# A change to a kernel

A Trainium2 kernel in raw Bass. Each change is traced through the code before it is run; then its result is given, and at the end why.

## The inputs

From the reference program:

~~~python
D_MODEL = 1024
BATCH = 1
SEQ = 256
DEPTH = 2
DEC_BATCH = 1
DEC_SEQ = 512
PAST_LEN = 128
GRID_W = 64
N_MIXERS = 2
EXPAND = 2
BRANCH_WIDTH = EXPAND * D_MODEL
SSD_HEAD_DIM = 64
SSD_HEADS = BRANCH_WIDTH // SSD_HEAD_DIM
SSD_GROUPS = 4
SSD_STATE = 128
SSD_CONV = 5
SSD_CHUNK = 128
SSD_CONV_DIM = BRANCH_WIDTH + 2 * SSD_GROUPS * SSD_STATE
NA_HEAD_DIM = 64
NA_HEADS = BRANCH_WIDTH // NA_HEAD_DIM
NA_KH = 8
NA_KW = 16
MEM_TOKENS = 256
MEM_HEADS = 4
MEM_HEAD_DIM = D_MODEL // MEM_HEADS
MEM_WIDTH = MEM_HEADS * MEM_HEAD_DIM
MIX_WIDTH = BRANCH_WIDTH + MEM_WIDTH
SSD_IN = MIX_WIDTH + SSD_CONV_DIM + 2 * SSD_HEADS + MEM_WIDTH
NA_IN = MIX_WIDTH + 3 * BRANCH_WIDTH + MEM_WIDTH
N_SSD_LAYERS = (DEPTH + 1) // 2
N_NA_LAYERS = DEPTH // 2
EPS = 1e-6
kernel_name = 'hybrid_ssd_natten_memory_encoder'
_drawn_inputs = setup_inputs
def setup_inputs(seed: int = 0) -> dict:
    key = jax.random.key(seed)
    ks = jax.random.split(key, 20)
    f32 = jnp.float32
    def nrm(k, shape, scale):
        return jax.random.normal(k, shape, f32) * scale
    def dt_bias(k):
        dt = jnp.exp(jax.random.uniform(k, (N_SSD_LAYERS, SSD_HEADS), f32,
                                        np.log(1e-3), np.log(1e-1)))
        return dt + jnp.log(-jnp.expm1(-dt))
    def a_log(k):
        return jnp.log(jax.random.uniform(k, (N_SSD_LAYERS, SSD_HEADS), f32, 1.0, 16.0))
    return {
        'x_prompt': nrm(ks[0], (BATCH, SEQ, D_MODEL), 1.0),
        'x_sample': nrm(ks[1], (DEC_BATCH, DEC_SEQ, D_MODEL), 1.0),
        'mem_prompt': nrm(ks[2], (BATCH, MEM_TOKENS, D_MODEL), 1.0),
        'mem_sample': nrm(ks[3], (DEC_BATCH, MEM_TOKENS, D_MODEL), 1.0),
        'pre_g': 1.0 + nrm(ks[4], (DEPTH, D_MODEL), 0.02),
        'post_g': 1.0 + nrm(ks[5], (DEPTH, D_MODEL), 0.02),
        'mem_g': 1.0 + nrm(ks[6], (DEPTH, D_MODEL), 0.02),
        'w_mem_kv': nrm(ks[7], (DEPTH, D_MODEL, 2 * MEM_WIDTH), D_MODEL ** -0.5),
        'w_out': nrm(ks[8], (DEPTH, MIX_WIDTH, D_MODEL), MIX_WIDTH ** -0.5),
        'ssd_w_in': nrm(ks[9], (N_SSD_LAYERS, D_MODEL, SSD_IN), D_MODEL ** -0.5),
        'ssd_conv_w': nrm(ks[10], (N_SSD_LAYERS, SSD_CONV, SSD_CONV_DIM), SSD_CONV ** -0.5),
        'ssd_conv_b': nrm(ks[11], (N_SSD_LAYERS, SSD_CONV_DIM), 0.02),
        'ssd_dt_bias_f': dt_bias(ks[12]),
        'ssd_dt_bias_b': dt_bias(ks[13]),
        'ssd_a_log_f': a_log(ks[14]),
        'ssd_a_log_b': a_log(ks[15]),
        'ssd_d': 1.0 + nrm(ks[16], (N_SSD_LAYERS, SSD_HEADS), 0.02),
        'ssd_norm_g': 1.0 + nrm(ks[17], (N_SSD_LAYERS, BRANCH_WIDTH), 0.02),
        'na_w_in': nrm(ks[18], (N_NA_LAYERS, D_MODEL, NA_IN), D_MODEL ** -0.5),
        'na_rpb': nrm(ks[19], (N_NA_LAYERS, NA_HEADS, 2 * NA_KH - 1, 2 * NA_KW - 1), 0.1),
    }
def setup_inputs(seed=0):
    import zlib
    import numpy as np
    out = dict(_drawn_inputs(seed))
    spreads = {}
    factors = {'mem_g': 8.0, 'ssd_d': 14.027, 'ssd_norm_g': 8.413, 'na_rpb': 22.668}
    for name, (base, spread) in spreads.items():
        noise = np.random.default_rng([zlib.crc32(name.encode()), seed]).standard_normal(out[name].shape)
        drawn = base * np.exp(spread * noise) if base else spread * noise
        out[name] = jnp.asarray(drawn.astype(out[name].dtype))
    for name, factor in factors.items():
        out[name] = (out[name] * factor).astype(out[name].dtype)
    return out
~~~

## The kernel

This version passes the check below. Parts that the changes do not touch are left out, as marked.

~~~python
from contextlib import ExitStack
import concourse.bass as bass
from concourse import mybir
P = 128
D = 1024
KC = D // P
NP_, NS = 256, 512
T = NP_ + NS
NT = T // P
MIX = 3072
INNER = 2048
CONV = 3072
HEADS = 32
PAIRS = HEADS // 2
# ... lines 15 to 22 left out
N_Q, N_K, N_V, N_QM = MIX, MIX + INNER, MIX + 2 * INNER, MIX + 3 * INNER
class Count:
    def __init__(self, start=0):
        self.base, self.k, self.start, self.per = 0, start, start, None
    def enter(self, i, per):
        self.at, self.per, self.base = self.k, per, i * per
    def leave(self, trips):
        assert self.k - self.at == self.per, (self.k - self.at, self.per)
        self.k, self.base = self.at + self.per * trips, 0
    def next(self):
        self.k += 1
    @property
    def value(self):
        return self.base + self.k
class Chain:
    def __init__(self, eng, sem, start=0):
        self.eng, self.sem, self.n = eng, sem, Count(start)
    def add(self, ins):
        ins.then_inc(self.sem, 1)
        self.n.next()
        return self.n.value
    def wait(self, value=None):
        self.eng.wait_ge(self.sem, self.n.value if value is None else value)
# ... lines 46 to 48 left out
def encoder_kernel(nc, x_prompt, x_sample, mem_prompt, mem_sample, pre_g, post_g, mem_g, w_mem_kv, w_out,
# ... lines 50 to 52 left out
    with ctx:
        ctx.enter_context(nc.allow_non_contiguous_dma(reason="small constants"))
        def sb(name, shape, dt=F32):
            return ctx.enter_context(nc.sbuf_tensor(name, shape, dt))
        def sem(name):
            return ctx.enter_context(nc.semaphore(name))
        Hh, Hl = sb("Hh", [P, KC, T], F32R), sb("Hl", [P, KC, T], F32R)
        Wraw = sb("Wraw", [P, 2, 1024])
        Wh, Wl = sb("Wh", [P, 2, 1024], F32R), sb("Wl", [P, 2, 1024], F32R)
        Mh, Ml = sb("Mh", [P, 2, T], F32R), sb("Ml", [P, 2, T], F32R)
        acc = sb("acc", [P, NT, D])
        ident, mask_u, mask_l, ones = (sb(n, [P, P]) for n in ("ident", "mask_u", "mask_l", "ones"))
        eps = sb("eps", [P, 1])
# ... lines 66 to 68 left out
        bank = [ctx.enter_context(nc.psum_tensor(f"bank{i}", [P, 512], F32)) for i in range(8)]
        DB, A = bank[0:2], bank[2:8]
# ... lines 71 to 88 left out
        x1_dram = dram("x1_dram", [T, D])
# ... lines 90 to 94 left out
        raw_landed = [sem("raw_landed0"), sem("raw_landed1")]
        w_ready, unit_done = sem("w_ready"), sem("unit_done")
        half_done, dense_free = sem("half_done"), sem("dense_free")
        out_done, out_added = sem("out_done"), sem("out_added")
        mix_ready = sem("mix_ready")
        passed = sem("passed")
        dve_c, act_c, pool_c = sem("dve_c"), sem("act_c"), sem("pool_c")
        U = {k: Count() for k in ("sp", "pool", "pe", "act", "dve")}
        HF, HD = ({k: Count() for k in ("pe", "act", "dve")} for _ in range(2))
        OF, OD = ({k: Count() for k in ("pe", "dve", "sp")} for _ in range(2))
        MX = {k: Count() for k in ("pe", "dve")}
        CH = {"dve": Count(), "act": Count(), "pool": Count()}
# ... lines 107 to 110 left out
        def load_unit(sp, src, dims):
            s = U["sp"].k % 2
            dst = Wraw[:, s, :].rearrange("p (k c) -> p k c", k=dims)
            sp.wait_ge(w_ready, U["sp"].value + 1)
            settle(sp)
            sp.dma_start(dst, src).then_inc(raw_landed[s], 16)
            U["sp"].next()
        def load_f(sp, w, col):
            load_unit(sp, w.rearrange("(k p) c -> p k c", p=P)[:, :, col], KC)
        def load_out(sp, layer, rows):
            w = w_out[layer, rows, :].rearrange("(k p) c -> p k c", p=P)
            for h in range(2):
                load_unit(sp, w[:, :, h * 512:(h + 1) * 512], 2)
        def split_unit(pool):
            u, c = U["pool"], CH["pool"]
            s = u.k % 2
            pool.wait_ge(raw_landed[s], u.base * 8 + 16 * (u.k // 2 + 1))
            pool.wait_ge(unit_done, u.value + 1)
            settle(pool)
            pool.tensor_scalar(Wh[:, s, :], Wraw[:, s, :], 1.0, 1.0, ALU.mult, ALU.mult).then_inc(pool_c, 1)
            c.next()
            pool.wait_ge(pool_c, c.value)
            pool.tensor_tensor(Wl[:, s, :], Wraw[:, s, :], Wh[:, s, :].bitcast(F32), ALU.subtract)\
                .then_inc(w_ready, 1)
            u.next()
        def settle(eng):
            eng.sem_inc(passed, 1)
        def pe_dense(pe, spans=SPAN, units=1, H=None):
# ... lines 139 to 141 left out
            pe.wait_ge(w_ready, u.value + 3)
            wh = Wh[:, s, :].rearrange("p (k c) -> p k c", k=KC)
            wl = Wl[:, s, :].rearrange("p (k c) -> p k c", k=KC)
            for t0, t1 in spans:
                pe.wait_ge(dense_free, h.value + 1)
                for k in range(KC):
                    for i, (w, x) in enumerate(((wh, hh), (wh, hl), (wl, hh))):
                        mm = pe.matmul(DB[h.k % 2][:, 0:t1 - t0], w[:, k, :], x[:, k, t0:t1],
                                       start=(k == 0 and i == 0), stop=(k == KC - 1 and i == 2))
                h.next()
                if t1 == spans[-1][1]:
                    mm.then_inc(unit_done, units)
                else:
                    mm.then_inc(half_done, 1)
                    hd.next()
            for _ in range(units):
                u.next()
        def act_take(act, fns, units=1):
            u, h, hd = U["act"], HF["act"], HD["act"]
            for n, fn in enumerate(fns):
                if n < len(fns) - 1:
                    act.wait_ge(half_done, hd.value + 1)
                    hd.next()
                else:
                    for _ in range(units):
                        u.next()
                    act.wait_ge(unit_done, u.value + 2)
                fn(DB[h.k % 2]).then_inc(dense_free, 1)
                h.next()
        def take_spans(act, dst, func=ACT.Copy, scale=1.0):
            act_take(act, [lambda b: act.activation(dst[:, 0:NP_], b[:, 0:NP_], func, scale=scale),
                           lambda b: act.activation(dst[:, NP_:T], b[:, 0:NS], func, scale=scale)])
        def pe_out(pe):
            u, o, od, m = U["pe"], OF["pe"], OD["pe"], MX["pe"]
            m.next()
            pe.wait_ge(mix_ready, m.value)
            for half in range(2):
                s = u.k % 2
                pe.wait_ge(w_ready, u.value + 3)
                wh = Wh[:, s, :].rearrange("p (k c) -> p k c", k=2)
                wl = Wl[:, s, :].rearrange("p (k c) -> p k c", k=2)
                for i in range(NT):
                    pe.wait_ge(out_added, o.value + 1)
                    for k in range(2):
                        for j, (x, w) in enumerate(((Mh, wh), (Ml, wh), (Mh, wl))):
                            mm = pe.matmul(A[4 + o.k % 2][:, :], x[:, k, i * P:(i + 1) * P], w[:, k, :],
                                           start=(k == 0 and j == 0), stop=(k == 1 and j == 2))
                    o.next()
                    if i < NT - 1:
                        mm.then_inc(out_done, 1)
                        od.next()
# ... lines 193 to 201 stand in the diff
                    if i < NT - 1:
                        od.next()
                        dve.wait_ge(out_done, od.value)
                    else:
                        dve.wait_ge(unit_done, u.value + 2)
                    dve.tensor_tensor(dst, A[4 + o.k % 2][:, :], dst, ALU.add).then_inc(out_added, 1)
                    o.next()
        def loop(eng, trips, counts):
            class L:
                def __enter__(s):
                    s.l = eng.Fori(0, trips)
                    i = s.l.__enter__()
                    for c, per in counts:
                        c.enter(i, per)
                    return i
                def __exit__(s, *a):
                    r = s.l.__exit__(*a)
                    if a[0] is None:
                        for c, _ in counts:
                            c.leave(trips)
                    return r
            return L()
        def setup():
            with nc.Block() as block:
                @block.gpsimd
                def _(pool):
                    c = chain(pool, "pool")
                    pool.sem_inc(w_ready, 2)
                    c.add(pool.memset(ident[:, :], 0.0))
                    c.add(pool.memset(mask_u[:, :], 1.0))
                    c.add(pool.memset(mask_l[:, :], 1.0))
                    c.add(pool.memset(ones[:, :], 1.0))
                    c.link(pool.memset(eps[:, :], EPS))
                    c.add(pool.affine_select(out=ident[:, :], in_=ident[:, :], compare_op=ALU.not_equal, fill=1.0,
                                             base=0, pattern=[[-1, P]], channel_multiplier=1))
                    c.add(pool.affine_select(out=mask_u[:, :], in_=mask_u[:, :], compare_op=ALU.is_ge, fill=0.0,
                                             base=0, pattern=[[1, P]], channel_multiplier=-1))
                    c.link(pool.affine_select(out=mask_l[:, :], in_=mask_l[:, :], compare_op=ALU.is_ge, fill=0.0,
                                              base=0, pattern=[[-1, P]], channel_multiplier=1))
                @block.tensor
                def _(pe):
                    pe.sem_inc(unit_done, 2)
# ... lines 244 to 247 left out
                def _(dve):
                    dve.sem_inc(out_added, 2)
        class Norm:
            def __init__(self, name, tiles, gain, where, xn, small, H=None):
                self.tiles, self.gain, self.where, self.xn, self.H = tiles, gain, where, xn, H or (Hh, Hl)
                self.ss, self.sd, self.r = small
                self.sums, self.roots, self.normed, self.turned, self.hi, self.lo = (
                    sem(f"{name}_{x}") for x in ("sums", "roots", "normed", "turned", "hi", "lo"))
            def act_sums(self, act, junk, ready=None, then=None):
                n = len(self.tiles)
                for i, x in enumerate(self.tiles):
# ... lines 259 to 262 left out
                    act.activation(junk, x, ACT.Square, accum_out=self.ss[:, i:i + 1]).then_inc(self.sums, 1)
# ... lines 264 to 268 left out
            def act_turned(self, act, i):
                for half in range(2):
                    act.wait_ge(self.turned, 2 * i + half + 1)
                    k = slice(4 * half, 4 * half + 4)
                    act.activation(self.where(self.H[0], k, i), self.src(i, half), ACT.Copy).then_inc(self.hi, 1)
# ... lines 274 to 282 left out
            def dve_normed(self, dve, i):
                if i >= 2:
                    dve.wait_ge(self.turned, 2 * (i - 1))
                dve.scalar_tensor_tensor(self.xn[i % 2], self.tiles[i], self.r[:, i:i + 1], self.gain,
                                         ALU.mult, ALU.mult).then_inc(self.normed, 1)
            def dve_low(self, dve, i):
                for half in range(2):
                    k = slice(4 * half, 4 * half + 4)
                    dve.wait_ge(self.hi, 2 * i + half + 1)
                    dve.tensor_tensor(self.where(self.H[1], k, i), self.src(i, half),
                                      self.where(self.H[0], k, i).bitcast(F32), ALU.subtract).then_inc(self.lo, 1)
            def pe(self, pe, i):
                pe.wait_ge(self.normed, i + 1)
                for half in range(2):
                    if 2 * i + half >= 4:
                        pe.wait_ge(self.lo, 2 * i + half - 3)
# ... lines 299 to 316 left out
        def memory_phase(phase, L):
            w_in = (ssd_w_in if L == 0 else na_w_in)[0]
# ... lines 319 to 323 left out
            gain = r(D)
# ... lines 325 to 331 left out
            qm, zm, pT, gated = (heads.enter_context(nc.sbuf_tensor(f"{x}{L}", [P, 2, T], F32))[:, :, :]
# ... lines 333 to 335 left out
            mem_landed = [sem(f"{n}mem_landed{i}") for i in range(2)]
            x_landed = [sem(f"{n}x_landed{i}") for i in range(2)]
            gain_landed = sem(n + "gain_landed")
            v_turned, v_taken, scored, max_ready, prob_ready, prob_normed = (
                sem(n + x) for x in ("v_turned", "v_taken", "scored", "max_ready", "prob_ready", "prob_normed"))
            p_turned, pT_ready, mixed, gate_ready, hi_ready = (
                sem(n + x) for x in ("p_turned", "pT_ready", "mixed", "gate_ready", "hi_ready"))
            stored = sem(n + "stored")
# ... lines 344 to 367 left out
            with heads, nc.Block() as block:
                @block.sync
                def _(sp):
# ... lines 371 to 373 left out
                    sp.dma_start(gain, mem_g[L:L + 1, :].broadcast_to([P, D])).then_inc(gain_landed, 16)
# ... lines 375 to 379 left out
                    for u in range(16):
                        if u == 2:
                            sp.wait_ge(mem_norm.normed, 4)
                            sp.dma_start(gain, pre_g[L:L + 1, :].broadcast_to([P, D])).then_inc(gain_landed, 16)
# ... lines 384 to 398 left out
                    if L == 0:
                        sp.wait_ge(out_added, OF["sp"].value + 2)
                        sp.dma_start(macc_dram.rearrange("(i p) c -> p i c", p=P), acc[:, :, :])\
                            .then_inc(stored, 16)
                        sp.wait_ge(stored, 16)
# ... lines 404 to 409 left out
                def _(act):
# ... lines 411 to 432 left out
                    for h in range(4):
                        if h:
                            act.wait_ge(gate_ready, 3 * h)
                            if h > 1:
                                act.wait_ge(unit_done, out_unit(h - 2))
                            act.activation(Mh[:, :, :], gated, ACT.Copy).then_inc(hi_ready, 1)
                        for s in range(2):
                            take_spans(act, zm[:, s, :], ACT.Silu)
                        for t in range(NT):
                            if t % 2 == 0:
                                act.wait_ge(max_ready, h * 3 + t // 2 + 1)
                            act.activation(prob[:, t, :], A[t // 2][:, (t % 2) * 256:(t % 2 + 1) * 256], ACT.Exp,
                                           bias=nmax[:, t:t + 1], accum_out=psum_[:, t:t + 1])\
# ... lines 446 to 583 left out
        def ssd_phase(phase):
            w_in = ssd_w_in[0]
# ... lines 586 to 595 left out
            seg, low, dec = r(NT, 2, P), r(NT, 2, P), r(NT, 2, P)
            z, y, sq = r(T), r(T), r(T)
            prev = r(2, 4, P)
# ... lines 599 to 603 left out
            sd = btok[:, 0, 0:NT]
# ... lines 605 to 626 left out
            LAST = PAIRS - 1
# ... lines 628 to 650 left out
            with nc.Block() as block:
# ... lines 652 to 749 left out
                def _(act):
# ... lines 751 to 753 left out
                    act_take(act, [lambda b: act.activation(dx[0:64, 0:NP_], b[0:64, 0:NP_], ACT.Identity,
                                                            bias=dtb[0:64, 0:1]),
                                   lambda b: act.activation(dx[0:64, NP_:T], b[0:64, 0:NS], ACT.Identity,
                                                            bias=dtb[0:64, 0:1])])
# ... lines 758 to 764 left out
                    def take_raw(j, m):
# ... lines 766 to 768 left out
                        def part(at, to, w):
                            def take(b):
                                act.activation(raw[:, s, at:at + w], b[:, 0:w], ACT.Copy)
                                return act.activation(conv[:, s, to:to + w], b[:, 0:w], ACT.Copy,
                                                      scale=cw[:, m + 48:m + 49])
                            return take
                        act_take(act, [part(2, 0, NP_), part(NP_ + 4, NP_ + 2, NS)])
                    def silu(j, m, dst):
                        act.wait_ge(conv_done, j + 1)
                        for t0, t1 in SPAN:
                            o = t0 and 2
                            i = act.activation(dst[:, t0:t1], conv[:, j % 2, t0 + o:t1 + o], ACT.Silu,
                                               bias=cw[:, m + 120:m + 121])
# ... lines 782 to 860 left out
                def _(dve):
# ... lines 862 to 868 left out
                    dve.tensor_scalar(dw[x64, :], du[x64, :], 1.0, None, ALU.add).then_inc(dt_dve, 1)
# ... lines 870 to 903 left out
                    dve.tensor_tensor(w_tok, w_tok, dt_tok, ALU.mult).then_inc(dt_dve, 1)
# ... lines 905 to 912 left out
                    def low_part(n):
                        dve.wait_ge(hi_ready, n + 1)
                        i = dve.scalar_tensor_tensor(Ml[:, n % 2, :], y, cw[:, n + 144:n + 145],
                                                     Mh[:, n % 2, :].bitcast(F32), ALU.mult, ALU.subtract)
                        if n % 2:
                            i.then_inc(mix_ready, 1)
                        else:
                            c.link(i)
                    for n in range(PAIRS):
# ... lines 922 to 950 left out
                        dve.tensor_tensor(dec, dec, low, ALU.add).then_inc(dd_ready, 1)
# ... lines 952 to 957 left out
                        dve.tensor_tensor(seg, seg, low, ALU.min).then_inc(seg_ready, 1)
# ... lines 959 to 976 left out
                        dve.tensor_tensor(dec, dec, seg, ALU.mult).then_inc(dec_ready, 1)
# ... lines 978 to 992 left out
                        if n:
                            dve.wait_ge(hi_ready, n)
                            dve.wait_ge(sq_done, n)
                            dve.wait_ge(mix_ready, mix0 + n // 2)
# ... lines 997 to 1000 left out
                        dve.tensor_tensor(y, y, z, ALU.mult).then_inc(gated, 1)
# ... lines 1002 to 1004 left out
                        if n % 2 == 0:
                            dve.wait_ge(gated, n + 1)
                            low_part(n)
                    dve.wait_ge(gated, PAIRS)
# ... lines 1009 to 1012 left out
                    dve.wait_ge(rooted, 1)
                    c.link(dve.reciprocal(rssd[:, :], sd))
                @block.tensor
                def _(pe):
# ... lines 1017 to 1046 left out
                    def group_bc(g):
                        pe.wait_ge(silu_done, b_silu(g))
                        pe.wait_ge(out_added, OF["pe"].value + 2)
# ... lines 1050 to 1054 left out
                        if g:
                            pe.wait_ge(gated, 4 * g)
# ... lines 1057 to 1061 left out
                    for n in range(PAIRS):
# ... lines 1063 to 1073 left out
                        for d, src in enumerate((F_SRC, B_SRC)):
# ... lines 1075 to 1082 left out
                        if n:
                            pe.wait_ge(gated, n)
# ... lines 1085 to 1087 left out
                        for ch in range(NT):
                            carries = [(d, dst.index(ch)) for d, dst in enumerate((F_DST, B_DST)) if ch in dst]
# ... lines 1090 to 1092 left out
                            for d, s in carries:
                                for h in range(2):
                                    mm = pe.matmul(chunk(A[0:2], ch)[H64[h], :], prev[:, d, s, H64[h]],
# ... lines 1096 to 1103 left out
                    pe.wait_ge(mix_ready, MX["pe"].value)
                    pe.wait_ge(sq_summed, PAIRS)
# ... lines 1106 to 1108 left out
        def attention_phase(phase):
            w_in = na_w_in[0]
            r = Region(phase)
# ... lines 1112 to 1118 left out
            NSC, NM = 1216, 960
            PTS = [(0, 0, 128, 1), (0, 128, 128, 3), (1, 0, 128, 3), (1, 128, 128, 4),
                   (2, 0, 128, 0), (3, 64, 128, 5), (4, 0, 128, 6), (5, 32, 128, 8),
                   (2, 128, 64, 2), (3, 0, 64, 4), (4, 128, 32, 8), (5, 0, 32, 7)]
            mask, Bm = r(NM), r(2, NM)
            gs, gq = r(2, 2, 256), r(2, 2, 192)
# ... lines 1125 to 1164 stand in the diff
                    c.link(pool.memset(mask, 0.0))
                    c.link(pool.memset(PT[:, :, 8:12, :], 0.0))
                    def bound(c0, n, rows, base, col, part):
                        m = mask[:, c0:c0 + n * rows].rearrange("p (j r) -> p j r", r=rows)
                        c.link(pool.affine_select(out=m, in_=m, compare_op=ALU.is_ge, fill=NEG, base=base,
                                                  pattern=[[col, n], [0, rows]], channel_multiplier=part))
# ... lines 1171 to 1175 left out
                    bound(448, 24, 8, 120, -8, 1)
                    bound(640, 40, 4, 35, 4, -1)
                    bound(640 + 16 * 4, 24, 4, -36, -4, 1)
                    bound(800, 24, 4, 3, 4, -1)
                    bound(800, 40, 4, 60, -4, 1)
                    def biases(n, a, prev):
# ... lines 1182 to 1188 stand in the diff
                                m, o = (x[:, c0:c1].rearrange("p (j r) -> p j r", r=rows) for x in (mask, Bm[:, h, :]))
                                src = g[:, a, h, :].rearrange("p (r j) -> p j r", r=rows)[
                                    :, j0:j0 + (c1 - c0) // rows, ::-1]
                                i = pool.tensor_tensor(o, m, src, ALU.add)
                        i.then_inc(bm_ready, 1)
                    def step(n, a, prev):
# ... lines 1195 to 1211 stand in the diff
                                               accum_out=sums[:, o, h:h + 1])
                        i.then_inc(prob_ready, 1)
# ... lines 1214 to 1220 stand in the diff
                            act.activation(PT[0:64, h, 8:10, :],
                                           bk[2][0:64, 0:256].rearrange("p (j q) -> p j q", q=P), ACT.Copy)
                            act.activation(PT[0:32, h, 10:12, :],
                                           bk[2][0:32, 256:512].rearrange("p (j q) -> p j q", q=P), ACT.Copy)\
# ... lines 1225 to 1238 stand in the diff
                            probs(n - 1, 1)
                        take_spans(act, qF, scale=1.0 / 8)
                        if prev:
# ... lines 1242 to 1285 stand in the diff
                        else:
                            c.link(i)
                    def scores(n):
# ... lines 1289 to 1295 stand in the diff
                                    1.0, -3e38, ALU.add, ALU.max, nmx[:, o, h:h + 1])
                                if b < len(B) - 1:
                                    c.add(i)
                            c.link(i)
                            dve.tensor_scalar(nmax[:, :, h], nmx[:, :, h], -1.0, None, ALU.mult)\
                                .then_inc(max_ready, 1)
# ... lines 1302 to 1321 stand in the diff
                        pe.wait_ge(dense_free, HF["pe"].value)
                        for j, t in enumerate(V_FROM):
                            mm = pe.transpose(A[2 + j // 4][:, (j % 4) * P:(j % 4 + 1) * P], vF[:, t:t + P], ident[:, :])
                        mm.then_inc(v_turned, 1)
                    def score(n):
                        pe.wait_ge(dense_free, HF["pe"].value)
                        pe.wait_ge(v_taken, n + 1)
                        pe.wait_ge(out_added, OF["pe"].value + 2)
                        for b, (bk, c0, w, q0, k0, _, _) in enumerate(B):
                            for h in range(2):
                                f = slice(64 * h, 64 * h + 64)
# ... lines 1333 to 1336 left out
                    def turn_p(n):
                        for h in range(2):
                            pe.wait_ge(prob_normed, n * 2 + (h + 1))
                            for j, (b, k0, w, _) in enumerate(PTS):
                                at = S_AT[b] + k0
                                mm = pe.transpose(A[3 * h + j // 4][0:w, (j % 4) * P:(j % 4 + 1) * P],
                                                  Sb[:, h, at:at + w], ident[:, :])
                            mm.then_inc(p_turned, 1)
                    def apply_v(n):
                        pe.wait_ge(pT_ready, n * 2 + 2)
                        for b, blk in enumerate(B):
                            o = blk[6]
                            bk, c0 = (0, (o - 2) * P) if o >= 2 else (1, o * P)
                            js = [j for j in range(12) if PTS[j][0] == b]
                            for j in js:
                                t = PTS[j][3]
                                for h in range(2):
                                    f = slice(64 * h, 64 * h + 64)
                                    mm = pe.matmul(A[bk][f, c0:c0 + P], vT[:, t, f], PT[:, h, j, :],
                                                   start=(j == js[0]), stop=(j == js[1]))
                        mm.then_inc(pv_done, 1)
                    def step(n, a, prev):
                        pe_dense(pe)
                        pe_dense(pe)
                        if prev:
                            turn_p(n - 1)
                        pe_dense(pe)
                        if prev:
                            apply_v(n - 1)
# ... lines 1366 to 1381 stand in the diff
            ss, sd, rr = r(NT), r(NT), r(NT)
            n = f"p{L}_"
            landed, res_landed, summed, squared, rooted, done, stored = (
                sem(n + x) for x in ("landed", "res_landed", "summed", "squared", "rooted", "done", "stored"))
            with nc.Block() as block:
                @block.sync
                def _(sp):
                    sp.dma_start(gain, post_g[L:L + 1, :].broadcast_to([P, D])).then_inc(landed, 16)
                    if L == 0:
                        sp.dma_start(macc, macc_dram.rearrange("(i p) c -> p i c", p=P)).then_inc(landed, 16)
                        sp.dma_start(res[:, 0:2, :], x_prompt[0].rearrange("(i p) c -> p i c", p=P)).then_inc(res_landed, 16)
                        sp.dma_start(res[:, 2:6, :], x_sample[0].rearrange("(i p) c -> p i c", p=P)).then_inc(res_landed, 16)
                    else:
                        sp.dma_start(res, x1_dram.rearrange("(i p) c -> p i c", p=P)).then_inc(res_landed, 32)
                    for i in range(NT):
                        sp.wait_ge(done, i + 1)
                        if L == 0:
                            dst = x1_dram[i * P:(i + 1) * P, :]
                        elif i < 2:
                            dst = y_prompt[0, i * P:(i + 1) * P, :]
                        else:
                            dst = y_sample[0, (i - 2) * P:(i - 1) * P, :]
                        sp.dma_start(dst, acc[:, i, :]).then_inc(stored, 16)
                    sp.wait_ge(stored, 16 * NT)
                @block.vector
                def _(dve):
                    c = chain(dve, "dve")
                    if L == 0:
                        dve.wait_ge(landed, 32)
                        for i in range(NT):
                            dve.scalar_tensor_tensor(acc[:, i, :], acc[:, i, :], rssd[:, i:i + 1], macc[:, i, :],
                                                     ALU.mult, ALU.add).then_inc(summed, 1)
                    dve.wait_ge(landed, 16)
                    dve.wait_ge(rooted, 1)
                    c.link(dve.reciprocal(rr, sd))
                    dve.wait_ge(res_landed, 32)
                    for i in range(NT):
                        c.link(dve.scalar_tensor_tensor(acc[:, i, :], acc[:, i, :], rr[:, i:i + 1], gain,
                                                        ALU.mult, ALU.mult))
                        dve.tensor_tensor(acc[:, i, :], acc[:, i, :], res[:, i, :], ALU.add).then_inc(done, 1)
                @block.scalar
                def _(act):
                    for i in range(NT):
                        if L == 0:
                            act.wait_ge(summed, i + 1)
                        if i:
                            act.wait_ge(squared, i)
                        act.activation(junk, acc[:, i, :], ACT.Square, accum_out=ss[:, i:i + 1]).then_inc(squared, 1)
                    act.wait_ge(squared, NT)
# ... lines 1431 to 1437 stand in the diff
        "ssd_w_in", "ssd_conv_w", "ssd_conv_b", "ssd_dt_bias_f", "ssd_dt_bias_b", "ssd_a_log_f", "ssd_a_log_b",
        "ssd_d", "ssd_norm_g", "na_w_in", "na_rpb"]
_OUTS = [(1, NP_, D), (1, NS, D)]
def kernel(**inputs):
    import numpy as _np
# ... lines 1443 to 1450 left out
    for i, shape in enumerate(_OUTS):
# ... lines 1452 to 1455 left out
~~~

## The check

Each version is built for the chip and then run in the instruction-level simulator with its race detector on. The run must end, and the outputs must be finite and agree with the reference within bounds. A version can fail by a data race, a semaphore race, a deadlock, NaN or inf, wrong values, a read of memory that it has not written, or a refusal by the build. The simulator fills memory that was never written with NaN and refuses most reads of bytes that still belong to an earlier tile.

## Change 1, to the kernel above

~~~diff
--- before.py
+++ after.py
@@ -193,9 +193,9 @@
                     else:
                         mm.then_inc(unit_done, 1)
                 u.next()
-        def dve_out(dve):
+        def dve_out(dve, halves=(0, 1)):
             u, o, od = U["dve"], OF["dve"], OD["dve"]
-            for half in range(2):
+            for half in halves:
                 u.next()
                 for i in range(NT):
                     dst = acc[:, i, half * 512:(half + 1) * 512]
@@ -1125,40 +1125,55 @@
             Sb = r(2, NSC)
             PT = r(2, 12, P)
             nmx, nmax, sums, rinv = (r(NT, 2) for _ in range(4))
+            res, gain, junk = r(NT, D), r(D), r(D)
+            ss, sd, rr = r(NT), r(NT), r(NT)
             (bm_ready, scored, max_ready, prob_ready, prob_normed, p_turned, pT_ready, pv_done,
              v_turned, v_taken, gated, hi_ready) = (
                 sem("n_" + x) for x in (
                     "bm_ready", "scored", "max_ready", "prob_ready", "prob_normed", "p_turned", "pT_ready",
                     "pv_done", "v_turned", "v_taken", "gated", "hi_ready"))
             bias_landed = [sem("n_bias_landed0"), sem("n_bias_landed1")]
+            res_landed, squared, rooted, inverted, normed, done, stored = (
+                sem("n_" + x) for x in ("res_landed", "squared", "rooted", "inverted", "normed", "done", "stored"))
+            OF_END = OF["pe"].k + 7 * 2 * NT + 2
+            LAST = PAIRS - 1
             ROWS = (4, 8)
-            def steps(eng, counts, step, end):
-                step(0, 0, False)
-                step(1, 1, True)
-                with loop(eng, PAIRS // 2 - 1, counts) as i:
-                    for a in range(2):
-                        step(i * 2 + (2 + a), a, True)
+            def out_after(n):
+                return n % 2 == 0 and 2 <= n < LAST - 1 or n == LAST
+            def steps(step, end):
+                for n in range(PAIRS):
+                    step(n, n % 2, n > 0)
                 end()
             with nc.Block() as block:
                 @block.sync
                 def _(sp):
                     def step(n, a, prev):
-                        if not isinstance(n, int):
+                        if n >= 2:
                             sp.wait_ge(bm_ready, n - 1)
-                            settle(sp)
                         for h in range(2):
                             for t, g, cols, rows, w in ((gs_dram, gs, 16, 8, 256), (gp_dram, gq, 32, 4, 192)):
                                 per = t.shape[2] * t.shape[3]
                                 win = bass.AP(t.tensor, 0, [[cols * per, HEADS], [per, cols], [t.shape[3], rows], [1, w]])
-                                sp.dma_start(g[:, a, h, :], win[bass.ds(n * 2 + h, 1), :, :, :])\
+                                sp.dma_start(g[:, a, h, :], win[n * 2 + h:n * 2 + h + 1, :, :, :])\
                                     .then_inc(bias_landed[a], 16)
                         for base in (N_V, N_Q):
-                            load_f(sp, w_in, bass.ds(n * P + base, P))
-                        load_f(sp, w_in, bass.ds(n * P + N_K, P))
-                        load_f(sp, w_in, bass.ds(n * P, P))
-                        if a == 0 and prev:
-                            load_out(sp, 1, bass.ds(n * P - 256, 256))
-                    steps(sp, [(U["sp"], 10)], step, lambda: load_out(sp, 1, slice(14 * P, 16 * P)))
+                            load_f(sp, w_in, slice(n * P + base, n * P + base + P))
+                        load_f(sp, w_in, slice(n * P + N_K, n * P + N_K + P))
+                        load_f(sp, w_in, slice(n * P, n * P + P))
+                        if n == 1:
+                            sp.dma_start(gain, post_g[1:2, :].broadcast_to([P, D])).then_inc(res_landed, 16)
+                            sp.dma_start(res, x1_dram.rearrange("(i p) c -> p i c", p=P)).then_inc(res_landed, 16)
+                        if out_after(n):
+                            k = (n - 2) // 2 * 256
+                            load_out(sp, 1, slice(k, k + 256))
+                    def end():
+                        load_out(sp, 1, slice(14 * P, 16 * P))
+                        for i in range(NT):
+                            sp.wait_ge(done, i + 1)
+                            dst = y_prompt[0, i * P:(i + 1) * P, :] if i < 2 else y_sample[0, (i - 2) * P:(i - 1) * P, :]
+                            sp.dma_start(dst, acc[:, i, :]).then_inc(stored, 16)
+                        sp.wait_ge(stored, 16 * NT)
+                    steps(step, end)
                 @block.gpsimd
                 def _(pool):
                     c = chain(pool, "pool")
@@ -1182,7 +1197,6 @@
                         pool.wait_ge(bias_landed[a], (n - a) * 32 + 64)
                         if prev:
                             pool.wait_ge(max_ready, n * 2)
-                        settle(pool)
                         for h in range(2):
                             for g, c0, c1, j0, rows in ((gs, 0, 256, 0, 8), (gs, 256, 448, 8, 8), (gs, 448, 640, 0, 8),
                                                         (gq, 640, 800, 8, 4), (gq, 800, 960, 0, 4)):
@@ -1195,17 +1209,20 @@
                         split_unit(pool)
                         split_unit(pool)
                         biases(n, a, prev)
-                        for _ in range(4 if a == 0 and prev else 2):
+                        for _ in range(4 if out_after(n) else 2):
                             split_unit(pool)
                     def end():
                         split_unit(pool)
                         split_unit(pool)
-                    steps(pool, [(U["pool"], 10), (CH["pool"], 10)], step, end)
+                        pool.wait_ge(res_landed, 32)
+                        for i in range(NT):
+                            pool.wait_ge(normed, i + 1)
+                            pool.tensor_tensor(acc[:, i, :], acc[:, i, :], res[:, i, :], ALU.add).then_inc(done, 1)
+                    steps(step, end)
                 @block.scalar
                 def _(act):
                     def probs(n, h):
                         act.wait_ge(max_ready, n * 2 + (h + 1))
-                        settle(act)
                         for b, (_, _, w, _, _, _, o) in enumerate(B):
                             s = Sb[:, h, S_AT[b]:S_AT[b] + w]
                             i = act.activation(s, s, ACT.Exp, bias=nmax[:, o, h:h + 1],
@@ -1214,7 +1231,6 @@
                     def take_pt(n):
                         for h in range(2):
                             act.wait_ge(p_turned, n * 2 + (h + 1))
-                            settle(act)
                             bk = A[3 * h:3 * h + 3]
                             act.activation(PT[:, h, 0:4, :], bk[0][:, :].rearrange("p (j q) -> p j q", q=P), ACT.Copy)
                             act.activation(PT[:, h, 4:8, :], bk[1][:, :].rearrange("p (j q) -> p j q", q=P), ACT.Copy)
@@ -1225,14 +1241,15 @@
                                 .then_inc(pT_ready, 1)
                     def take_vt(n):
                         act.wait_ge(v_turned, n + 1)
-                        settle(act)
                         act.activation(vT[:, 0:4, :], A[2][:, :].rearrange("p (j f) -> p j f", f=P), ACT.Copy)
                         act.activation(vT[:, 4:8, :], A[3][:, :].rearrange("p (j f) -> p j f", f=P), ACT.Copy)
                         act.activation(vT[:, 8, :], A[4][:, 0:P], ACT.Copy).then_inc(v_taken, 1)
                     def high(n, a):
                         act.wait_ge(gated, n + 1)
-                        settle(act)
                         act.activation(Mh[:, a, :], y, ACT.Copy).then_inc(hi_ready, 1)
+                    def out_units():
+                        U["act"].next()
+                        U["act"].next()
                     def step(n, a, prev):
                         take_spans(act, vF)
                         if prev:
@@ -1242,44 +1259,52 @@
                             take_pt(n - 1)
                         take_spans(act, kF)
                         take_vt(n)
-                        if prev:
+                        if prev and n < LAST:
                             high(n - 1, 1 - a)
+                        elif n == LAST:
+                            act.wait_ge(gated, n)
                         take_spans(act, z, ACT.Silu)
-                        if a == 0 and prev:
-                            U["act"].next()
-                            U["act"].next()
+                        if out_after(n):
+                            out_units()
                         probs(n, 0)
                     def end():
-                        probs(15, 1)
-                        take_pt(15)
-                        high(15, 1)
-                        U["act"].next()
-                        U["act"].next()
-                    steps(act, [(U["act"], 10), (HF["act"], 16), (HD["act"], 8)], step, end)
+                        probs(LAST, 1)
+                        act.wait_ge(unit_done, U["act"].value + 2)
+                        high(LAST - 1, 0)
+                        take_pt(LAST)
+                        high(LAST, 1)
+                        out_units()
+                        for i in range(NT):
+                            act.wait_ge(out_added, OF_END + 2 * (i + 1))
+                            if i:
+                                act.wait_ge(squared, i)
+                            act.activation(junk, acc[:, i, :], ACT.Square, accum_out=ss[:, i:i + 1]).then_inc(squared, 1)
+                            act.wait_ge(squared, i + 1)
+                            act.activation(sd[:, i:i + 1], ss[:, i:i + 1], ACT.Sqrt, scale=1.0 / D, bias=eps[:, 0:1])\
+                                .then_inc(rooted, 1)
+                    steps(step, end)
                 @block.vector
                 def _(dve):
                     c = chain(dve, "dve")
                     def norm(n):
                         for h in range(2):
                             dve.wait_ge(prob_ready, n * 2 + (h + 1))
-                            settle(dve)
                             c.link(dve.reciprocal(rinv[:, :, h], sums[:, :, h]))
                             for b, (_, _, w, _, _, _, o) in enumerate(B):
                                 s = Sb[:, h, S_AT[b]:S_AT[b] + w]
                                 i = dve.tensor_scalar(s, s, rinv[:, o, h:h + 1], None, ALU.mult)
                             i.then_inc(prob_normed, 1)
-                    def finish(n, a):
+                    def gate(n):
                         dve.wait_ge(pv_done, n + 1)
                         dve.wait_ge(dense_free, n * 8 + (Z0 + 8))
-                        settle(dve)
                         for q, (t0, t1) in enumerate(SPAN):
                             rows = ROWS[q]
                             i = dve.tensor_tensor(y[:, t0:t1].rearrange("p (r c) -> p c r", r=rows),
                                                   A[1 - q][:, 0:t1 - t0].rearrange("p (c r) -> p c r", r=rows),
                                                   z[:, t0:t1].rearrange("p (c r) -> p c r", r=rows), ALU.mult)
                         i.then_inc(gated, 1)
+                    def low(n, a):
                         dve.wait_ge(hi_ready, n + 1)
-                        settle(dve)
                         i = dve.tensor_tensor(Ml[:, a, :], y, Mh[:, a, :].bitcast(F32), ALU.subtract)
                         if a:
                             i.then_inc(mix_ready, 1)
@@ -1289,7 +1314,6 @@
                         dve.wait_ge(bm_ready, n + 1)
                         for h in range(2):
                             dve.wait_ge(scored, n * 2 + (h + 1))
-                            settle(dve)
                             for b, (bk, c0, w, _, _, m, o) in enumerate(B):
                                 i = dve.tensor_tensor_reduce(
                                     Sb[:, h, S_AT[b]:S_AT[b] + w], A[3 * h + bk][:, c0:c0 + w], Bm[:, h, m:m + w],
@@ -1302,20 +1326,43 @@
                     Z0 = HF["dve"].value + 2
                     def step(n, a, prev):
                         if prev:
-                            finish(n - 1, 1 - a)
+                            gate(n - 1)
+                            if n < LAST:
+                                low(n - 1, 1 - a)
                         for _ in range(4):
                             U["dve"].next()
                         for _ in range(8):
                             HF["dve"].next()
-                        if a == 0 and prev:
+                        if out_after(n) and n < LAST:
                             dve_out(dve)
                         scores(n)
+                        if n == LAST:
+                            dve_out(dve, (0,))
                         norm(n)
                     def end():
-                        finish(15, 1)
-                        dve_out(dve)
-                    steps(dve, [(U["dve"], 10), (HF["dve"], 16), (OF["dve"], 12), (OD["dve"], 10),
-                                (CH["dve"], 2 * (2 + 12) + 1)], step, end)
+                        dve_out(dve, (1,))
+                        low(LAST - 1, 0)
+                        dve.wait_ge(hi_ready, LAST)
+                        gate(LAST)
+                        low(LAST, 1)
+                        dve.wait_ge(res_landed, 32)
+                        for _ in range(2):
+                            U["dve"].next()
+                        def finish(i):
+                            dve.wait_ge(rooted, i + 1)
+                            dve.reciprocal(rr[:, i:i + 1], sd[:, i:i + 1]).then_inc(inverted, 1)
+                            dve.wait_ge(inverted, i + 1)
+                            dve.scalar_tensor_tensor(acc[:, i, :], acc[:, i, :], rr[:, i:i + 1], gain,
+                                                     ALU.mult, ALU.mult).then_inc(normed, 1)
+                        for i in range(NT):
+                            for half in range(2):
+                                dst = acc[:, i, half * 512:(half + 1) * 512]
+                                dve.wait_ge(out_done, OD["dve"].value + 2 * i + half + 1)
+                                dve.tensor_tensor(dst, A[4 + half][:, :], dst, ALU.add).then_inc(out_added, 1)
+                            if i:
+                                finish(i - 1)
+                        finish(NT - 1)
+                    steps(step, end)
                 @block.tensor
                 def _(pe):
                     def turn_v():
@@ -1366,16 +1413,33 @@
                         turn_v()
                         pe_dense(pe)
                         if prev:
-                            if a == 0:
+                            if out_after(n) and n < LAST:
                                 pe_out(pe)
                             pe.wait_ge(gated, n)
                         score(n)
+                    def out_by_tile():
+                        u, m = U["pe"], MX["pe"]
+                        m.next()
+                        pe.wait_ge(mix_ready, m.value)
+                        pe.wait_ge(w_ready, u.value + 4)
+                        for i in range(NT):
+                            for half in range(2):
+                                s = (u.k + half) % 2
+                                wh = Wh[:, s, :].rearrange("p (k c) -> p k c", k=2)
+                                wl = Wl[:, s, :].rearrange("p (k c) -> p k c", k=2)
+                                pe.wait_ge(out_added, OF_END + 2 * i + half - 1)
+                                for k in range(2):
+                                    for j, (x, w) in enumerate(((Mh, wh), (Ml, wh), (Mh, wl))):
+                                        mm = pe.matmul(A[4 + half][:, :], x[:, k, i * P:(i + 1) * P], w[:, k, :],
+                                                       start=(k == 0 and j == 0), stop=(k == 1 and j == 2))
+                                mm.then_inc(out_done, 1)
                     def end():
-                        turn_p(15)
-                        apply_v(15)
                         pe_out(pe)
-                    steps(pe, [(U["pe"], 10), (HF["pe"], 16), (HD["pe"], 8), (OF["pe"], 12), (OD["pe"], 10),
-                               (MX["pe"], 1)], step, end)
+                        pe.wait_ge(out_added, OF["pe"].value + 2)
+                        turn_p(LAST)
+                        apply_v(LAST)
+                        out_by_tile()
+                    steps(step, end)
         def post_phase(phase, L):
             r = Region(phase)
             macc, res, gain, junk = r(NT, D), r(NT, D), r(D), r(D)
@@ -1431,7 +1495,7 @@
                     act.activation(sd, ss, ACT.Sqrt, scale=1.0 / D, bias=eps[:, 0:1]).then_inc(rooted, 1)
         setup()
         for run in (lambda phase: memory_phase(phase, 0), ssd_phase, lambda phase: post_phase(phase, 0),
-                    lambda phase: memory_phase(phase, 1), attention_phase, lambda phase: post_phase(phase, 1)):
+                    lambda phase: memory_phase(phase, 1), attention_phase):
             with ExitStack() as phase:
                 run(phase)
 _INS = ["x_prompt", "x_sample", "mem_prompt", "mem_sample", "pre_g", "post_g", "mem_g", "w_mem_kv", "w_out",
~~~

### Trace

1. Hunks in order.
 - `dve_out` takes `halves`.
 - The attention phase gains `res, gain, junk, ss, sd, rr`, seven semaphores, `OF_END`, `LAST`, `out_after` and an unrolled `steps`.
 - SP: static slices, `gain`/`res` loads at n=1, `load_out` under `out_after`, final stores.
 - Pool: `settle` removed, split counts changed, residual add at the end.
 - ACT: `high(14)` moves to `end`; squares and roots are added per tile.
 - DVE: `finish` becomes `gate` and `low`; step 15 does `scores`, then half of `dve_out`; the tail is per tile.
 - PE: `pe_out` under `out_after(n) and n < LAST`; the seventh `pe_out` goes to `end`, before `turn_p(LAST)`; `out_by_tile` is new (banks A[4], A[5]).
 - The last `post_phase` is dropped.

2. Which rows go out when? `out_after` holds for n = 2, 4, ..., 12 and 15. SP's `k = (n - 2) // 2 * 256` gives 0 at n=2, 1280 at n=12 and 1536 at n=15; `end` loads 14*128 = 1792 to 2048. Pairs 0-1, ..., 10-11, 12-13, 14-15 are all covered once. Seven full outputs of 12 tiles match `OF_END`'s `7 * 2 * NT`, and the `+ 2` matches `dve.sem_inc(out_added, 2)`.

3. Do the weight units line up at n=15? SP loads V, Q, K, Z, out0, out1, then two more. Pool splits 2, runs `biases(15)`, splits 4, then 2 in `end`. PE takes four `pe_dense`, then `pe_out` in `end`, then `out_by_tile`. ACT and DVE advance by 4+2. The order agrees on all engines.

4. Can Mh be overwritten while the seventh output still reads it? At n=14 `high(13, 1)` fills slot 1; pair 14 needs slot 0, which holds pair 12. ACT now skips `high(14)` in step 15 and in `end` runs `act.wait_ge(unit_done, U["act"].value + 2)` first. `U["act"]` already includes out0 and out1 through `out_units()`, so the wait covers the seventh output whole. For `Ml`, `low(LAST - 1, 0)` waits `hi_ready` 15, which follows that. Closed.

5. Does `y` survive? `gate(14)` writes it at step 15, `high(14)` and `low(14)` read it in `end`, and `gate(LAST)` follows `dve.wait_ge(hi_ready, LAST)` and `low` on DVE, which is chained. ACT's `high(14)` has finished by hi_ready 15. Closed.

6. Which banks does the displaced `pe_out` use, and who still reads them? It writes `A[4 + o.k % 2]`, that is A[4] and A[5]. `scores` reads `A[3 * h + bk][:, c0:c0 + w]`. The widths per head come from `NSC` = 1216 fp32 columns; the Trainium skill's PSUM page gives 512 fp32 to a bank, so a head needs three banks: A[0..2] for h=0 and A[3..5] for h=1. A[4] and A[5] hold head 1's scores. `score`'s own `pe.wait_ge(out_added, OF["pe"].value + 2)` protects the opposite direction: earlier output adds before score writes.

7. Middle trip, n=12. PE: `turn_v` writes A[2..4], dense, then `pe_out`, then `score(12)`. Is A[4] free for `pe_out`? It waits `mix_ready` for pairs 10-11, given by `low(11, 1)` after hi_ready 12, which ACT gives in `high(11)` after `take_vt(12)`. So ACT has read A[4]. And scores(11) were read long before, since `turn_p(11)` waited on prob_normed. The same-step mix_ready is what closes this place.

8. Last trip, n=15. PE issues `score(15)`, then `end` calls `pe_out(pe)` at once. Its waits:
 - `pe.wait_ge(mix_ready, m.value)`: the seventh increment of this phase, from `low(13, 1)` at step 14. Score(15) already waited `gated` 15, which comes from `gate(14)`, later on DVE than `low(13)`. It is met.
 - `pe.wait_ge(w_ready, u.value + 3)`: out0's split. Pool needs `biases(15)`, which waits `max_ready` 30, i.e. scores(14), and unit K done, since out0 shares K's slot. Neither depends on scores(15).
 - `pe.wait_ge(out_added, o.value + 1)`: o stands at 72 in this phase; out_added is 2 ahead after step 12's 12 adds. Met for the first two tiles, i=0 into one of A[4]/A[5] and i=1 into the other.
 No wait in `pe_out` concerns `max_ready` or `prob_normed` of n=15.

9. Is there a closing line elsewhere? DVE's order is `scores(15)` then `dve_out(dve, (0,))`, which orders DVE's own reads only; it holds PE back from the third tile on, through out_added, not from the first two. `pe.wait_ge(out_added, OF["pe"].value + 2)` comes after `pe_out`. In the old code the final `pe_out` stood after `turn_p(15)`, with `pe.wait_ge(prob_normed, n * 2 + (h + 1))`, which implied scores had been read; that guard now comes later. The tail of `score` is left out (lines 1333 to 1336), the place of its matmul and `scored` increment; printed lines show no read-back wait there.

10. Timing: `scores(15)` for h=1 starts after `scored` 32, the end of score(15), and after h=0's six reductions. PE's next instruction is a matmul with `start=True` into A[4] or A[5]. The write and DVE's read of the same bank are unordered, and the write most likely comes first, also making head 1's scores of pair 15 wrong. The PSUM page adds that TensorE writing a bank while VectorE reads it is itself a collision error.

11. Remaining places. `turn_p(15)` follows all seven outputs' adds. `out_by_tile` waits `OF_END + 2*i + half - 1`: for i=0 `OF_END - 1` and `OF_END`, both reached; i=5, half=1 needs `OF_END + 10`, the add of tile 4's half 1 (count 2*4+2), and reuses A[5] correctly. DVE's `out_done` waits rise by 1 from `OD["dve"].value`, matching one increment per group. ACT's square of tile i waits `OF_END + 2 * (i + 1)`, both halves added. `finish` waits `rooted`, `inverted`; Pool waits `normed` and `res_landed` 32; SP waits `done`. Pool's operands are SBUF. `res_landed` is always waited at the full 32. These close. Whether `r(...)` has space for 32 KiB more cannot be formed, as `Region` is left out.

12. Forecast: the loops end and counts agree, but PE may overwrite A[4] and A[5] after `score(15)` with no line ordering it against DVE's `scores(15)` read for h=1. The race detector should report this PSUM conflict before any comparison of values.

Verdict before the run: it fails with a data race (chance of passing: 7 in 100).

### Result

The version failed with a data race.

~~~text
PsumBankConflict: PSUM bank conflict (core 0): DVE READ(bank6) and the earlier PE WRITE(bank6) both use PSUM bank 6, partitions 0-31, and nothing orders them: the earlier instruction is PE instruction #11240 and engine DVE is only synchronized with PE instructions through #11234.
Prior Instruction I-19876 :  PE Matmult out=[dt.float32@bank6_set:[[512, 128], [1, 512]]] in=[dt.float32r@Wl_set+1536:[[2048, 128], [1, 512]], dt.float32r@Mh_set+768:[[1536, 128], [1, 128]]] start_tensor_calc=False stop_tensor_calc=True tile_size=(128, 128) tile_position=(0, 0)  update:S[out_done]++1
Current Instruction I-14793 : DVE TENSOR_TENSOR_REDUCE_ADD_MAX out=[dt.float32@R4_set+11392:[[25032, 128], [1, 192]], dt.float32@R4_set+15173:[[25032, 128], [1, 1]]] in=[dt.float32@bank6_set:[[512, 128], [1, 192]], dt.float32@R4_set+7168:[[25032, 128], [1, 192]], -300000000000000000000000000000000000000, 1] isa_opcode=174 verify=True op_name=TENSOR_TENSOR_REDUCE_ADD_MAX rd1_en=True subdim=0 shape=CustomDveShape.TTSS imm2=0.0 row=1 perf_max=0 stateful=False 
~~~

## Trying a fix

Step 10 found it: bank6 is `A[4]`; PE #11240 is the sixth matmul of the first `pe_out` tile, and DVE's I-14793 is head 1's `scores(15)`. PE lacks a wait on those reads; `max_ready` 32 is raised after both heads' reads, covering `A[5]` too.

~~~diff
--- before.py
+++ after.py
@@ -1435,4 +1435,5 @@
                                 mm.then_inc(out_done, 1)
                     def end():
+                        pe.wait_ge(max_ready, 2 * PAIRS)
                         pe_out(pe)
                         pe.wait_ge(out_added, OF["pe"].value + 2)
~~~

`max_ready` reaches 32 only after `c.link` has waited for head 1's reductions, so every read of `A[4]` and `A[5]` precedes `pe_out`. No cycle appears: `scores(15)` needs `scored` 32 and `bm_ready` 16, neither of which rests on this output. No count changes. The remaining risk is a fault in the rewritten tail that the conflict hid; its printed waits agree. Chance of passing: 83 in 100.

The patched version passed the check.

The patched version passed, so the held `pe_out` neither deadlocks nor exposes a second fault in the simulator; it was not run on a chip. The patch cures the fault and gives up only the overlap of the seventh output's first two tiles with `scores(15)`. One reading rested on left-out lines: `c.link` having waited, on the body of `link`. That #11240 is a first tile's sixth matmul follows from the message: `Mh_set+768` is `k` = 1 and `i` = 0, and `Wl` with `stop_tensor_calc=True` is the last of the six. The second half's first tile needs adds that DVE makes only after `scores(15)`.

## Why change 1 failed

A PSUM writer has to be ordered after another engine's last read of the bank and quadrants that it reuses; here the preset lead of 2 in `out_added` lets step 12's adds, which are older than `scores(15)`, meet the waits of the first two tiles, and so frees both banks at the start. Earlier outputs precede `score(n)`. The old final `pe_out` came after `turn_p(15)`, whose `prob_normed` wait protected these banks.

On hardware the outputs could be wrong too (not run): the code allows the overwrite, and the Trainium skill's PSUM page says an overlapping TensorE write and VectorE read of one bank and quadrant is a collision error with wrong data.

The trace in hindsight. Steps 8 to 10 decided it, and they hold. The message settles step 10's "A[4] or A[5]" as A[4], with the write first; the second tile's A[5] was equally open. Recounts hold: 72 earlier groups, `max_ready` 30, `scored` 32, `OF_END + 10`. Step 9 leaned on the left-out tail of `score`, and step 10's "six reductions" on the left-out `B`; the message agrees with the first. The space doubt of step 11 is settled, since the failing version was built and ran, and the rewritten tail that step 11 closed passes in the patched version.

To carry over. When a PSUM writer is moved ahead of the step whose wait used to imply the last read of its banks, check that some remaining wait covers that read, and count how many writes a preset lead in a free-slot semaphore lets through first.
